# Out-projection superblocks: weight-difference blocks formed in a separate SBUF buffer, with earlier release of the raw staging slots

A Trainium2 kernel in raw Bass, reviewed for correctness before it was run.

## The reference

~~~python
import math
import jax, jax.numpy as jnp
from jax import lax
import numpy as np
D_MODEL = 2048
BATCH = 1
SEQ = 256
DEPTH = 1
HEAD_DIM = 128
A_Q_HEADS = 8
A_KV_HEADS = 2
A_WINDOW = 128
A_BLOCK = 128
B_HEADS = 8
GRID_W = 64
B_WIN_R = 8
B_WIN_C = 16
B_QBLK_R = 8
B_QBLK_C = 16
D_FF = 5632
MACARON_W = 0.5
RMS_EPS = 1e-6
NEG_INF = -1e30
A_Q_W = A_Q_HEADS * HEAD_DIM
A_KV_W = A_KV_HEADS * HEAD_DIM
B_W = B_HEADS * HEAD_DIM
IN_PROJ_W = A_Q_W + 2 * A_KV_W + 3 * B_W + 2 * D_MODEL
kernel_name = "hybrid_window_gqa_natten2d_macaron"
def rms_norm(x, g):
    xf = x.astype(jnp.float32)
    y = xf * lax.rsqrt(jnp.mean(xf * xf, axis=-1, keepdims=True) + RMS_EPS)
    return (y * g.astype(jnp.float32)).astype(x.dtype)
def swiglu_ffn(x, w_in, w_out):
    g, u = jnp.split(x @ w_in, 2, axis=-1)
    return (jax.nn.silu(g) * u) @ w_out
def alibi_slopes(n_heads):
    return np.array([2.0 ** (-8.0 * (i + 1) / n_heads) for i in range(n_heads)], dtype=np.float32)
def windowed_gqa(q, k, v, sink):
    b, s, hq, d = q.shape
    hkv = k.shape[2]
    grp = hq // hkv
    nb = s // A_BLOCK
    nshift = 1 + 2 * (A_WINDOW // A_BLOCK)
    span = nshift * A_BLOCK
    pad = ((0, 0), (A_WINDOW, A_WINDOW), (0, 0), (0, 0))
    kp = jnp.pad(k, pad)
    vp = jnp.pad(v, pad)
    kb = jnp.concatenate([kp[:, j * A_BLOCK: j * A_BLOCK + s].reshape(b, nb, A_BLOCK, hkv, d)
                          for j in range(nshift)], axis=2)
    vb = jnp.concatenate([vp[:, j * A_BLOCK: j * A_BLOCK + s].reshape(b, nb, A_BLOCK, hkv, d)
                          for j in range(nshift)], axis=2)
    qb = q.reshape(b, nb, A_BLOCK, hkv, grp, d)
    scores = jnp.einsum('bnqkgd,bnskd->bnkgqs', qb, kb).astype(jnp.float32) * (d ** -0.5)
    a = np.arange(A_BLOCK)[:, None]
    jj = np.arange(span)[None, :]
    absd = np.abs(a + A_WINDOW - jj).astype(np.float32)
    key_pos = np.arange(nb)[:, None, None] * A_BLOCK - A_WINDOW + jj[None]
    valid = (absd[None] <= A_WINDOW) & (key_pos >= 0) & (key_pos < s)
    slopes = alibi_slopes(hq).reshape(hkv, grp, 1, 1)
    bias = jnp.asarray(-slopes * absd[None, None])
    logits = jnp.where(jnp.asarray(valid)[None, :, None, None], scores + bias[None, None], NEG_INF)
    sink_l = jnp.broadcast_to(sink.astype(jnp.float32).reshape(1, 1, hkv, grp, 1, 1),
                              logits.shape[:-1] + (1,))
    p = jax.nn.softmax(jnp.concatenate([logits, sink_l], axis=-1), axis=-1)[..., :-1]
    out = jnp.einsum('bnkgqs,bnskd->bnqkgd', p.astype(v.dtype), vb)
    return out.reshape(b, s, hq * d)
def neighbourhood_attention_2d(q, k, v, rpb):
    b, s, h, d = q.shape
    rows = s // GRID_W
    kr = min(B_WIN_R, rows)
    kc = min(B_WIN_C, GRID_W)
    qr = math.gcd(rows, B_QBLK_R)
    qc = math.gcd(GRID_W, B_QBLK_C)
    lr = min(qr + kr - 1, rows)
    lc = min(qc + kc - 1, GRID_W)
    nrb = rows // qr
    ncb = GRID_W // qc
    rs = np.clip(np.arange(rows) - kr // 2, 0, rows - kr)
    cs = np.clip(np.arange(GRID_W) - kc // 2, 0, GRID_W - kc)
    key_rows = np.minimum(rs[::qr], rows - lr)[:, None] + np.arange(lr)
    key_cols = np.minimum(cs[::qc], GRID_W - lc)[:, None] + np.arange(lc)
    q_rows = np.arange(nrb)[:, None] * qr + np.arange(qr)
    q_cols = np.arange(ncb)[:, None] * qc + np.arange(qc)
    dr = key_rows[:, None, :] - q_rows[:, :, None]
    dc = key_cols[:, None, :] - q_cols[:, :, None]
    rstart = rs[q_rows][:, :, None]
    cstart = cs[q_cols][:, :, None]
    vr = (key_rows[:, None, :] >= rstart) & (key_rows[:, None, :] < rstart + kr)
    vc = (key_cols[:, None, :] >= cstart) & (key_cols[:, None, :] < cstart + kc)
    full = (nrb, ncb, qr, qc, lr, lc)
    valid = (vr[:, None, :, None, :, None] & vc[None, :, None, :, None, :]).reshape(nrb, ncb, qr * qc, lr * lc)
    ridx = np.broadcast_to(np.clip(dr + B_WIN_R - 1, 0, 2 * B_WIN_R - 2)[:, None, :, None, :, None], full)
    cidx = np.broadcast_to(np.clip(dc + B_WIN_C - 1, 0, 2 * B_WIN_C - 2)[None, :, None, :, None, :], full)
    ridx = ridx.reshape(nrb, ncb, qr * qc, lr * lc)
    cidx = cidx.reshape(nrb, ncb, qr * qc, lr * lc)
    bias = rpb.astype(jnp.float32)[:, ridx, cidx].transpose(1, 2, 0, 3, 4)
    def gather_blocks(t):
        t5 = t.reshape(b, rows, GRID_W, h, d)
        tr = jnp.take(t5, key_rows.reshape(-1), axis=1).reshape(b, nrb, lr, GRID_W, h, d)
        tb = jnp.take(tr, key_cols.reshape(-1), axis=3).reshape(b, nrb, lr, ncb, lc, h, d)
        return tb.transpose(0, 1, 3, 2, 4, 5, 6).reshape(b, nrb, ncb, lr * lc, h, d)
    qg = q.reshape(b, nrb, qr, ncb, qc, h, d).transpose(0, 1, 3, 2, 4, 5, 6).reshape(b, nrb, ncb, qr * qc, h, d)
    kg = gather_blocks(k)
    vg = gather_blocks(v)
    scores = jnp.einsum('bijqhd,bijkhd->bijhqk', qg, kg).astype(jnp.float32) * (d ** -0.5)
    logits = jnp.where(jnp.asarray(valid)[None, :, :, None], scores + bias[None], NEG_INF)
    p = jax.nn.softmax(logits, axis=-1)
    out = jnp.einsum('bijhqk,bijkhd->bijqhd', p.astype(v.dtype), vg)
    out = out.reshape(b, nrb, ncb, qr, qc, h * d).transpose(0, 1, 3, 2, 4, 5)
    return out.reshape(b, s, h * d)
def hybrid_mixer(u, w_in, b_gate, sink_a, rpb_b, w_up_a, w_up_b, w_out):
    b, s, _ = u.shape
    cuts = np.cumsum([A_Q_W, A_KV_W, A_KV_W, B_W, B_W, B_W, D_MODEL]).tolist()
    qa, ka, va, qb, kb, vb, ga, gb = jnp.split(u @ w_in, cuts, axis=-1)
    bga, bgb = jnp.split(b_gate, 2)
    ya = windowed_gqa(qa.reshape(b, s, A_Q_HEADS, HEAD_DIM),
                      ka.reshape(b, s, A_KV_HEADS, HEAD_DIM),
                      va.reshape(b, s, A_KV_HEADS, HEAD_DIM), sink_a) @ w_up_a
    yb = neighbourhood_attention_2d(qb.reshape(b, s, B_HEADS, HEAD_DIM),
                                    kb.reshape(b, s, B_HEADS, HEAD_DIM),
                                    vb.reshape(b, s, B_HEADS, HEAD_DIM), rpb_b) @ w_up_b
    m = jax.nn.sigmoid(ga + bga) * ya + jax.nn.sigmoid(gb + bgb) * yb
    return m @ w_out
def setup_inputs(seed: int = 0) -> dict:
    key = jax.random.key(seed)
    ks = jax.random.split(key, 20)
    f32 = jnp.float32
    def w(k, shape, fan_in):
        return jax.random.normal(k, shape, f32) * (fan_in ** -0.5)
    def gain(k):
        return 1.0 + 0.05 * jax.random.normal(k, (DEPTH, D_MODEL), f32)
    return {
        "x": jax.random.normal(ks[0], (BATCH, SEQ, D_MODEL), f32),
        "ffn1_pre_g": gain(ks[1]),
        "ffn1_w_in": w(ks[2], (DEPTH, D_MODEL, 2 * D_FF), D_MODEL),
        "ffn1_w_out": w(ks[3], (DEPTH, D_FF, D_MODEL), D_FF),
        "ffn1_post_g": gain(ks[4]),
        "mix_pre_g": gain(ks[5]),
        "w_in": w(ks[6], (DEPTH, D_MODEL, IN_PROJ_W), D_MODEL),
        "b_gate": 0.01 * jax.random.normal(ks[7], (DEPTH, 2 * D_MODEL), f32),
        "sink_a": jax.random.normal(ks[8], (DEPTH, A_Q_HEADS), f32),
        "rpb_b": 0.02 * jax.random.normal(ks[9], (DEPTH, B_HEADS, 2 * B_WIN_R - 1, 2 * B_WIN_C - 1), f32),
        "w_up_a": w(ks[10], (DEPTH, A_Q_W, D_MODEL), A_Q_W),
        "w_up_b": w(ks[11], (DEPTH, B_W, D_MODEL), B_W),
        "w_out": w(ks[12], (DEPTH, D_MODEL, D_MODEL), D_MODEL),
        "mix_post_g": gain(ks[13]),
        "ffn2_pre_g": gain(ks[14]),
        "ffn2_w_in": w(ks[15], (DEPTH, D_MODEL, 2 * D_FF), D_MODEL),
        "ffn2_w_out": w(ks[16], (DEPTH, D_FF, D_MODEL), D_FF),
        "ffn2_post_g": gain(ks[17]),
    }
def reference(x, ffn1_pre_g, ffn1_w_in, ffn1_w_out, ffn1_post_g, mix_pre_g, w_in, b_gate, sink_a,
              rpb_b, w_up_a, w_up_b, w_out, mix_post_g, ffn2_pre_g, ffn2_w_in, ffn2_w_out, ffn2_post_g):
    h = x
    for l in range(DEPTH):
        f1 = swiglu_ffn(rms_norm(h, ffn1_pre_g[l]), ffn1_w_in[l], ffn1_w_out[l])
        h = h + MACARON_W * rms_norm(f1, ffn1_post_g[l])
        mix = hybrid_mixer(rms_norm(h, mix_pre_g[l]), w_in[l], b_gate[l], sink_a[l], rpb_b[l],
                           w_up_a[l], w_up_b[l], w_out[l])
        h = h + rms_norm(mix, mix_post_g[l])
        f2 = swiglu_ffn(rms_norm(h, ffn2_pre_g[l]), ffn2_w_in[l], ffn2_w_out[l])
        h = h + MACARON_W * rms_norm(f2, ffn2_post_g[l])
    return h
_drawn_inputs = setup_inputs
def setup_inputs(seed=0):
    import zlib
    import numpy as np
    out = dict(_drawn_inputs(seed))
    spreads = {}
    factors = {'b_gate': 8.0, 'rpb_b': 6.602, 'ffn2_post_g': 3.582}
    for name, (base, spread) in spreads.items():
        noise = np.random.default_rng([zlib.crc32(name.encode()), seed]).standard_normal(out[name].shape)
        drawn = base * np.exp(spread * noise) if base else spread * noise
        out[name] = __import__('jax').numpy.asarray(drawn.astype(out[name].dtype))
    for name, factor in factors.items():
        out[name] = (out[name] * factor).astype(out[name].dtype)
    return out
~~~

## The kernel before

This version passed the check below.

Parts that the change does not touch are left out, as marked.

~~~python
import concourse.bass as bass
from concourse import mybir
import numpy as np
F32 = mybir.dt.float32
F32R = mybir.dt.float32r
ALU = mybir.AluOpType
ACT = mybir.ActivationFunctionType
AX = mybir.AxisListType
P = 128
SEQ = 256
TT = SEQ // P
D = 2048
DC = D // P
DFF = 5632
FC = DFF // P
NB = 512
QK_BLOCKS = 9
GATE_BLOCKS = 2 * D // NB
A_Q, A_KV, B_H = 8, 2, 8
HD = 128
SCALE = HD ** -0.5
GRID_W, ROWS = 64, SEQ // 64
RPB_C = 31
RPB_USED = 2 * ROWS - 1
PADW = 2 * GRID_W - 1
EPS = 1e-6
RAW = 4
WS = 8
SKEW = 8
UNITS = 24
LATE = 8
XT_PIECES = [(0, 1), (1, 1)] + [(c, 2) for c in range(2, DC, 2)]
RPB_FIRST = 32
RPB_EVERY = 36
WARM = 18
OUT_S = 4
S_OPS = 8
# ... lines 38 to 49 left out
OUT_PLACES = [placed(out_order(pair)) for pair in range(2)]
PAIR_OPS = 2 * FC + 4 * OUT_S
PAIR_PIECES = FC
SUMS_DONE = [max(o + S_OPS for side, k, o, p in places if side == 2) for places in OUT_PLACES]
A_DONE = [max(o + (S_OPS if side == 2 else 2) for side, k, o, p in places if side != 1) for places in OUT_PLACES]
OUT_DONE = [A_DONE[0], PAIR_OPS, PAIR_OPS + A_DONE[1], 2 * PAIR_OPS]
FOLD_AT = [SUMS_DONE[pair] + 8 for pair in range(2)]
EVAC_AT = [FOLD_AT[0] + 4, A_DONE[1] + 8]
EXTRA = 2 * PAIR_OPS - 4 * FC
FFN_IN_BLOCKS = 2 * DFF // NB
OUT_BLOCKS = D // NB
C_F1IN = 0
C_F1OUT = C_F1IN + FFN_IN_BLOCKS * DC
C_QKV = C_F1OUT + 2 * PAIR_OPS
C_GATE = C_QKV + QK_BLOCKS * DC
C_UP = C_GATE + GATE_BLOCKS * DC
C_WOUT = C_UP + OUT_BLOCKS * 2 * A_Q
C_F2IN = C_WOUT + OUT_BLOCKS * DC
C_F2OUT = C_F2IN + FFN_IN_BLOCKS * DC
C_END = C_F2OUT + 2 * PAIR_OPS
B_F1IN = 0
B_F1OUT = B_F1IN + FFN_IN_BLOCKS
B_QKV = B_F1OUT + OUT_BLOCKS
B_GATE = B_QKV + QK_BLOCKS
B_UP = B_GATE + GATE_BLOCKS
B_WOUT = B_UP + 2 * OUT_BLOCKS
B_F2IN = B_WOUT + OUT_BLOCKS
B_F2OUT = B_F2IN + FFN_IN_BLOCKS
B_END = B_F2OUT + OUT_BLOCKS
M_F1 = 0
M_MIX = FFN_IN_BLOCKS // 2
# ... lines 81 to 83 left out
Z_QK = Z_N1 + 1
Z_MIX = Z_QK + 7
Z_N2 = Z_MIX + OUT_BLOCKS
Z_F2 = Z_N2 + 1
QK_HEADS = [(0, 4), (4, 4), (8, 2), (10, 4), (14, 4), (18, 4), (22, 4)]
SLOPES = [2.0 ** (-8.0 * (i + 1) / A_Q) for i in range(A_Q)]
def freed_before(b):
    return b // 2 * TT
CROSSED = ([(0, c) for c in range(12)] + [(1, c) for c in range(12)] + [(0, c) for c in range(12, DC)]
           + [(1, c) for c in range(12, DC)])
def chunks_through(b):
    if b == B_QKV:
        return C_QKV + DC + SKEW
    if b in (B_WOUT, B_WOUT + 1):
        return C_WOUT + len(CROSSED) - 4 * (B_WOUT + 1 - b)
    for first_b, c_out in ((B_F2OUT, C_F2OUT), (B_F1OUT, C_F1OUT)):
        if first_b <= b < first_b + OUT_BLOCKS:
            return c_out + OUT_DONE[b - first_b]
    for first_b, first_c, chunks in ((B_F2IN, C_F2IN, DC), (B_WOUT, C_WOUT, DC), (B_UP, C_UP, 8),
                                     (B_QKV, C_QKV, DC), (B_F1IN, C_F1IN, DC)):
        if b >= first_b:
            return first_c + (b - first_b + 1) * chunks
def piece_of(c):
    return c // 2 if c < C_QKV else (c - EXTRA) // 2
def ops_through(piece):
    for c_out, first in ((C_F1OUT, C_F1OUT // 2), (C_F2OUT, piece_of(C_F2OUT))):
        if first <= piece < first + 2 * PAIR_PIECES:
            pair, p = divmod(piece - first, PAIR_PIECES)
            side, k, o, at = [x for x in OUT_PLACES[pair] if x[3] <= p][-1]
            return c_out + pair * PAIR_OPS + o + (S_OPS if side == 2 else 2)
    return 2 * piece + 2 + (EXTRA if piece >= piece_of(C_QKV) else 0)
def in_second_ring(c):
    return any(n - WS <= c < n or n + WS <= c < n + 2 * WS for n in (C_QKV, C_F2IN))
def slots_of(c):
    return 2 * WS if any(n - WS <= c < n + 2 * WS for n in (C_QKV, C_F2IN)) else WS
def roots_through(norm, t=0):
    return norm + norm // 2 + 1 + (t if norm % 2 else 0)
def unit_tile(u):
    if u < 2 * SKEW:
        return u % SKEW, range(u // SKEW, u // SKEW + 1)
    return u - SKEW, range(TT)
def layer_kernel(nc, x, ffn1_pre_g, ffn1_w_in, ffn1_w_out, ffn1_post_g, mix_pre_g, w_in, b_gate,
                 sink_a, rpb_b, w_up_a, w_up_b, w_out, mix_post_g, ffn2_pre_g, ffn2_w_in,
                 ffn2_w_out, ffn2_post_g, alibi_dist, natten_mask, x_turned, pre_gains, out):
    from contextlib import ExitStack
    ctx = ExitStack()
    with ctx:
        at = [((nc.sbuf_base + 31) // 32) * 32]
        def place(name, shape, dt, offset=None):
            size = int(np.prod(shape[1:])) * 4
            if offset is None:
                size = -(-size // 32) * 32
                offset = at[0]
                at[0] += size
            return nc.alloc_sbuf_tensor_at(name, shape, dt, offset=offset), offset
        h, _ = place("h", [P, TT, D], F32)
        XH, _ = place("XH", [P, DC, SEQ], F32R)
        XL, o_xl = place("XL", [P, DC, SEQ], F32R)
        MH, o_m = place("MH", [P, FC, SEQ], F32R)
        ML, _ = place("ML", [P, FC, SEQ], F32R)
        raw, _ = place("raw", [P, RAW, 2, NB], F32)
        WH, _ = place("WH", [P, WS, NB], F32R)
        WL, _ = place("WL", [P, WS, NB], F32R)
        tmp, o_tmp = place("tmp", [P, TT, NB], F32)
        YL, o_yl = place("YL", [P, 8, 2, SEQ], F32R)
        ident, _ = place("ident", [P, P], F32)
        gainT, _ = place("gainT", [P, 3 * DC], F32)
        sink, _ = place("sink", [P, A_Q], F32)
        ssq, _ = place("ssq", [P, 6, TT, OUT_BLOCKS], F32)
        ms, _ = place("ms", [P, 6, TT], F32)
        rstd, _ = place("rstd", [P, 6, TT], F32)
        neghalf, _ = place("neghalf", [P, TT], F32)
        smax, _ = place("smax", [P, 16, TT], F32)
        nmax, _ = place("nmax", [P, 16, TT], F32)
        psum_, _ = place("psum_", [P, 16, TT], F32)
# ... lines 159 to 163 left out
        QT, _ = place("QT", [P, 26, SEQ], F32, o); o += 26 * SEQ * 4
        V, _ = place("V", [P, TT, 10 * HD], F32, o); o += TT * 10 * HD * 4
        o_gates = o
        gates, _ = place("gates", [P, TT, 2 * D], F32, o); o += TT * 2 * D * 4
        biasB, _ = place("biasB", [P, B_H, TT, SEQ], F32, o)
        YH, _ = place("YH", [P, 8, 2, SEQ], F32R, o); o += 8 * 2 * SEQ * 4
        distA, _ = place("distA", [P, TT, SEQ], F32, o); o += TT * SEQ * 4
        o_mask = o
        maskB, _ = place("maskB", [P, TT, SEQ], F32, o); o += TT * SEQ * 4
        assert o == o_m + 2 * FC * SEQ * 4
        gp_mix, _ = place("gp_mix", [P, D], F32, o_gates)
        EH, _ = place("EH", [P, WS, NB], F32R, o_m)
        EL, _ = place("EL", [P, WS, NB], F32R, o_m + FC * SEQ * 4)
        prob = [place("prob_b", [P, TT, SEQ], F32)[0],
                place("prob_a", [P, TT, SEQ], F32, o_mask)[0]]
        Zprob, _ = place("Zprob", [P, 4 * TT * SEQ // 2], F32, o_tmp)
        Yprob = [place("Yprob0", [P, 4, TT * SEQ // 2], F32, o_yl + 12288)[0],
                 place("Yprob1", [P, 4, TT * SEQ // 2], F32, o_m)[0]]
        pscr = nc.dram_tensor("turned_probs", [P * 2 * TT * SEQ], F32)
        rpad, _ = place("rpad", [B_H * RPB_USED, PADW], F32, o_yl + 8192)
        xT, _ = place("xT", [P, DC, SEQ], F32, o_yl)
        Z, _ = place("Z", [P, TT, NB], F32, o_yl)
        Y, _ = place("Y", [P, TT, NB], F32, o_yl + 4096)
        Y2, _ = place("Y2", [P, TT, NB], F32, o_yl + 8192)
        Z2, _ = place("Z2", [P, TT, NB], F32, o_yl + 12288)
        X32, _ = place("X32", [P, 2, 2, SEQ], F32, o_yl + 8192)
        S32, _ = place("S32", [P, 2, 4, P], F32, o_yl + 12288)
        Zmix, _ = place("Zmix", [P, TT, NB], F32, o_m)
        Ymix, _ = place("Ymix", [P, TT, NB], F32, o_m + 4096)
        zscr = nc.dram_tensor("turned_blocks", [TT * P * NB], F32)
        zscr2 = nc.dram_tensor("turned_blocks2", [TT * P * NB], F32)
        rscr = nc.dram_tensor("rpb_padded", [B_H * RPB_USED * GRID_W * PADW], F32)
        acc = ctx.enter_context(nc.psum_tensor("acc", [P, 4, NB], F32))
        tp = ctx.enter_context(nc.psum_tensor("tp", [P, 4, NB], F32))
        def weight_hi(c):
            return (EH if in_second_ring(c) else WH)[:, c % WS, :]
        def weight_lo(c):
            return (EL if in_second_ring(c) else WL)[:, c % WS, :]
        def turned(u):
            return tp[:, u % 4, 0:len(unit_tile(u)[1]) * P]
        def unit_of(x, u):
            c, tiles = unit_tile(u)
            return x[:, c, tiles[0] * P:(tiles[-1] + 1) * P]
        def prob_turned(n, kt):
            return Yprob[n // 8][:, :, :].rearrange("p i (n t k s) -> p n k t i s", n=2, t=TT, k=TT)[:, n % 2, kt, :, :, :]
        def y_bank(n):
            return tp[:, 2 - n % 2, 0:SEQ]
        def by_tile(x):
            return x.rearrange("p (t i s) -> p t i s", t=TT, i=4)
# ... lines 213 to 219 left out
        def sem(name):
            return ctx.enter_context(nc.semaphore(name))
# ... lines 222 to 224 left out
        second_turned, second_stored, second_landed = map(sem, ["second_turned", "second_stored", "second_landed"])
        raw_landed = [sem(f"raw_landed{i}") for i in range(RAW)]
        gain_landed, sink_landed, post_gain_landed, gate_bias_landed, masks_landed = map(
            sem, ["gain_landed", "sink_landed", "post_gain_landed", "gate_bias_landed", "masks_landed"])
# ... lines 229 to 256 left out
        def _(sp):
            def store_blocks(z, units, di):
                sp.wait_ge(blocks_turned, TT * units + TT * di)
                sp.dma_start(zscr[:].rearrange("(t p f) -> p t f", t=TT, p=P), z[:, :, :]).then_inc(blocks_stored, 16)
            def fetch_blocks(y, units, di):
                sp.wait_ge(blocks_stored, 16 * units + 16 * di)
                for j in range(4):
                    src = bass.AP(zscr, j * P, [[NB, 32], [32 * NB, TT * 4], [1, P]])
                    sp.dma_start(y[32 * j:32 * j + 32, :, :].rearrange("p t (i f) -> p (t i) f", i=4), src).then_inc(blocks_landed, 16)
            def store_probs(g):
                sp.wait_ge(probs_turned, 2 * (g + 1))
                if g:
                    sp.wait_ge(probs_landed, 64 * g)
                sp.dma_start(pscr[:].rearrange("(p f) -> p f", p=P), Zprob[:, :]).then_inc(probs_stored, 16)
            def fetch_probs(g):
                sp.wait_ge(probs_stored, 16 * (g + 1))
                if g:
                    sp.wait_ge(y_done, 2 * g)
                row = 2 * TT * SEQ
                for j in range(4):
                    src = bass.AP(pscr, j * row // 4, [[row, 32], [32 * row, 4], [1, row // 4]])
                    sp.dma_start(Yprob[g // 4][32 * j:32 * j + 32, :, :], src).then_inc(probs_landed, 16)
            def load(chunk, weights, first, chunks, block, more=0, units=None, di=0, at=0, z=Z, y=Y, gap=4):
                for k in range(0, chunks, 2):
                    if units is not None and k == at:
                        store_blocks(z, units, di)
                    if units is not None and k == at + gap:
                        fetch_blocks(y, units, di)
                    piece = piece_of(chunk + k)
                    if piece >= RAW:
                        sp.wait_ge(lo_ready, ops_through(piece - RAW) + more)
                    src = weights[bass.ds(block, 1), first + k:first + k + 2, :, :].rearrange("b c p n -> p (b c) n")
                    sp.dma_start(raw[:, piece % RAW, :, :], src).then_inc(raw_landed[piece % RAW], 16)
            def store_second(n):
                sp.wait_ge(second_turned, TT * n)
                sp.dma_start(zscr2[:].rearrange("(t p f) -> p t f", t=TT, p=P), Z2[:, :, :]).then_inc(second_stored, 16)
            def fetch_second(n):
                sp.wait_ge(second_stored, 16 * n)
                for j in range(4):
                    src = bass.AP(zscr2, j * P, [[NB, 32], [32 * NB, TT * 4], [1, P]])
                    sp.dma_start(Y2[32 * j:32 * j + 32, :, :].rearrange("p t (i f) -> p (t i) f", i=4), src).then_inc(second_landed, 16)
            def load_piece(piece, weights, block, k):
                sp.wait_ge(lo_ready, ops_through(piece - RAW))
                src = weights[block:block + 1, k:k + 2, :, :].rearrange("b c p n -> p (b c) n")
                sp.dma_start(raw[:, piece % RAW, :, :], src).then_inc(raw_landed[piece % RAW], 16)
            def load_out(c_out, weights, units):
                for pair in range(2):
                    first = piece_of(c_out) + pair * PAIR_PIECES
                    for side, k, o, p in OUT_PLACES[pair]:
                        if pair == 0 and p == 8:
                            store_blocks(Z, units, 0)
                        if pair == 0 and p == 10:
                            fetch_blocks(Y, units, 0)
                        if side == 2:
                            load_piece(first + p, weights, 2 * pair, k)
                            load_piece(first + p + 1, weights, 2 * pair + 1, k)
                        else:
                            load_piece(first + p, weights, 2 * pair + side, k)
            def enter(n, c0, weights, other, units):
                load(c0, weights, 0, SKEW, 0)
                load(c0 + SKEW, weights, 0, SKEW, other)
                load(c0 + DC, weights, SKEW, 2, 0)
# ... lines 319 to 324 left out
                load(c0 + DC + SKEW, weights, SKEW, SKEW, other)
            def ffn(c_in, c_out, wi, wo, z0, begun=0):
                if begun:
                    load(c_in + begun, wi, begun - DC, 2 * DC - begun, DFF // NB)
# ... lines 329 to 331 left out
                load(c_in + 2 * DC, wi, 0, DC, 1)
                with sp.Fori(1, last) as i:
                    load(c_in + DC, wi, 0, DC, i + DFF // NB, i * (2 * DC), z0, i)
                    load(c_in + 2 * DC, wi, 0, DC, i + 1, i * (2 * DC))
                load(c_out - DC, wi, 0, DC, 2 * DFF // NB - 1, 0, z0 + last)
                load_out(c_out, wo, z0 + last + 1)
            def load_xT(i):
                c, k = XT_PIECES[i]
                sp.dma_start(xT[:, c:c + k, :], x_turned[c // 2, :, 0:k, :]).then_inc(xT_landed[i], 16)
            def load_chunk(c):
                done = raw_landed[c // 2] if c % 2 else even_landed[c // 2]
                sp.dma_start(raw[:, c // 2, c % 2, :], W1I[0, c, :, :]).then_inc(done, 16)
            load_xT(0)
            load_chunk(0)
# ... lines 346 to 357 left out
            for j in range(2):
                sp.dma_start(h[:, :, j * NB:(j + 1) * NB], x_tiles[:, :, j * NB:(j + 1) * NB]).then_inc(x_landed[j], 16)
                load(C_F1IN + 12 + 2 * j, W1I, 12 + 2 * j, 2, 0)
            for j in range(2, 4):
                sp.dma_start(h[:, :, j * NB:(j + 1) * NB], x_tiles[:, :, j * NB:(j + 1) * NB]).then_inc(x_landed[j], 16)
                load(C_F1IN + DC + 2 * j - 4, W1I, 2 * j - 4, 2, DFF // NB)
            ffn(C_F1IN, C_F1OUT, W1I, W1O, Z_F1, DC + 4)
# ... lines 365 to 398 left out
            for t in range(TT):
                for j in range(OUT_BLOCKS):
                    sp.wait_ge(h_ready, (2 * TT + t) * OUT_BLOCKS + j + 1)
                    sp.dma_start(out_tiles[:, t, j * NB:(j + 1) * NB], h[:, t, j * NB:(j + 1) * NB]).then_inc(stored, 16)
            sp.wait_ge(stored, 16 * TT * OUT_BLOCKS)
        @block.gpsimd
        def _(pool):
# ... lines 406 to 430 left out
            pool.wait_ge(pad_stored, 16 * B_H)
            pool.wait_ge(chunk_done, C_F1OUT)
            pool.dma_start(gp_ffn[:, :], ffn1_post_g.broadcast_to([P, D])).then_inc(post_gain_landed, 16)
            for t in range(TT):
# ... lines 435 to 458 left out
            inverse_root(4)
            pool.wait_ge(chunk_done, C_F2OUT)
            pool.dma_start(gp_ffn[:, :], ffn2_post_g.broadcast_to([P, D])).then_inc(post_gain_landed, 16)
            for t in range(TT):
                inverse_root_of(5, t)
        @block.scalar
        def _(act):
            def split_hi(c, more=0):
                if c in (0, 2):
                    act.wait_ge(even_landed[c // 2], 16)
                elif c % 2 == 0 or c in (1, 3):
                    act.wait_ge(raw_landed[piece_of(c) % RAW], 16 * (piece_of(c) // RAW + 1) + more * (16 // (2 * RAW)))
                if c >= WS:
                    act.wait_ge(chunk_done, c - slots_of(c) + 1 + more)
                act.activation(weight_hi(c), raw[:, piece_of(c) % RAW, c % 2, :], ACT.Copy).then_inc(hi_ready, 1)
            def piece_hi(op, piece):
                act.wait_ge(raw_landed[piece % RAW], 16 * (piece // RAW + 1))
                for i in range(2):
                    act.wait_ge(chunk_done, op + i - slots_of(op + i) + 1)
                    act.activation(weight_hi(op + i), raw[:, piece % RAW, i, :], ACT.Copy).then_inc(hi_ready, 1)
            def super_hi(op, pa, s):
                pb = pa + 1
                piece_hi(op, pa)
                act.wait_ge(raw_landed[pb % RAW], 16 * (pb // RAW + 1))
                act.wait_ge(chunk_done, op + 2 - WS + 1)
                act.activation(weight_hi(op + 2), raw[:, pb % RAW, 1, :], ACT.Copy).then_inc(hi_ready, 2)
                act.wait_ge(t_ready, 3 * s + 1)
                for i, (p, at) in enumerate(((pa, 0), (pb, 0))):
                    act.wait_ge(chunk_done, op + 4 + i - WS + 1)
                    act.activation(weight_hi(op + 4 + i), raw[:, p % RAW, at, :], ACT.Copy).then_inc(hi_ready, 1)
                act.wait_ge(t_ready, 3 * s + 3)
                for i, (p, at) in enumerate(((pa, 1), (pb, 1))):
                    act.wait_ge(chunk_done, op + 6 + i - WS + 1)
                    act.activation(weight_hi(op + 6 + i), raw[:, p % RAW, at, :], ACT.Copy).then_inc(hi_ready, 1)
            def round_sums(n, m):
                act.wait_ge(sums_step, 5 * (OUT_S // 2 * n + m + 1))
                act.activation(XH[:, 4 * m:4 * m + 4, :], S32[:, :, :, :].rearrange("p k s t -> p (k s t)"),
                               ACT.Copy).then_inc(sums_hi, 1)
            def copy_first(c, n, pair):
                act.wait_ge(chunk_done, c + SUMS_DONE[pair])
                act.activation(fold[:, 2, :], tp[:, 0, :], ACT.Copy).then_inc(first_copied, 1)
            def folded_squares(b, norm, j, count):
                act.wait_ge(folded, count)
                out_squares(b, norm, j)
            def out_pair(c, b, norm, n, pair, z0):
                first = piece_of(c - pair * PAIR_OPS) + pair * PAIR_PIECES
                for side, k, o, p in OUT_PLACES[pair]:
                    if side == 2:
                        super_hi(c + o, first + p, 2 * OUT_S * n + OUT_S * pair + k // 2)
                    else:
                        piece_hi(c + o, first + p)
                    if pair == 0 and o == 10:
# ... lines 511 to 521 left out
            def first_hi(c):
                for i, (first, _) in enumerate(XT_PIECES):
                    if c == first:
                        act.wait_ge(xT_landed[i], 16)
                act.activation(XH[:, c, :], xT[:, c, :], ACT.Copy, scale=gainT[:, c:c + 1]).then_inc(xt_hi, 1)
            def normed_hi(n, u):
                c = unit_tile(u)[0]
# ... lines 529 to 539 left out
            def squares_before(norm, j, t):
                count = TT * OUT_BLOCKS * norm + TT * j + t
                if count >= TT:
                    act.wait_ge(squares_ready, count - TT + 1)
            def h_square(n, j, t):
                if n:
# ... lines 546 to 559 left out
            def fetched_hi(y, z, dst, first, di=0):
                act.wait_ge(blocks_landed, 64 * (z + 1) + 64 * di)
                for t in range(TT):
                    act.activation(dst[:, bass.ds(first, 4), t * P:(t + 1) * P].rearrange("p a (i s) -> p a i s", i=4),
                                   y[:, t, :].rearrange("p (i a s) -> p a i s", i=4, a=4), ACT.Copy).then_inc(mt_hi, 1)
            def out_squares(b, norm, j):
                act.wait_ge(chunk_done, chunks_through(b))
# ... lines 567 to 578 left out
            def enter(n, chunk, b_last):
# ... lines 580 to 600 left out
                for c in range(DC):
# ... lines 602 to 605 left out
                    if c == 4:
                        for a in range(4, LATE):
                            late_hi(n, a)
            def ffn(c_in, c_out, b_in, b_out, z0, norm, n):
                if n == 0:
                    for c in range(DC):
# ... lines 612 to 643 left out
            def copy_qt(q, first, k):
                act.wait_ge(blocks_landed, 64 * (Z_QK + q + 1))
                act.activation(QT[:, first:first + k, 0:P].rearrange("p a (i s) -> p a i s", i=4),
                               Y[:, 0, :].rearrange("p (i a s) -> p a i s", i=4, a=4)[:, 0:k, :, :], ACT.Copy).then_inc(qt_act, 1)
            def exps(n, hd, a_head):
                act.wait_ge(nmax_ready, n + 1)
# ... lines 650 to 654 left out
            def split_y_hi(n, hd, a):
                act.wait_ge(y_done, n + 1)
                act.activation(YH[:, hd, a, :], y_bank(n), ACT.Copy).then_inc(y_hi, 1)
            def sigmoids(u):
                for side in range(2):
# ... lines 660 to 666 left out
            act.wait_ge(ident_ready, 2)
            act.activation(neghalf[:, :], ident[:, 0:TT], ACT.Copy, scale=0.0, bias=-0.5).then_inc(consts_ready, 1)
            act.wait_ge(gain_landed, 16)
            ffn(C_F1IN, C_F1OUT, B_F1IN, B_F1OUT, Z_F1, 0, 0)
# ... lines 671 to 710 left out
            enter(2, C_F2IN, B_F2IN - 1)
            ffn(C_F2IN, C_F2OUT, B_F2IN, B_F2OUT, Z_F2, 4, 2)
            for t in range(TT):
                half_squares(B_END - 1, 5, t)
        @block.vector
        def _(dve):
            steps = [0]
            def done(ins):
                steps[0] += 1
                ins.then_inc(dve_step, 1)
                dve.wait_ge(dve_step, steps[0])
            def split_lo(c, more=0):
                dve.wait_ge(hi_ready, c + 1 + more)
                dve.tensor_tensor(weight_lo(c), raw[:, piece_of(c) % RAW, c % 2, :],
                                  weight_hi(c).bitcast(F32), ALU.subtract).then_inc(lo_ready, 1)
            def piece_lo(op, piece):
                for i in range(2):
                    dve.wait_ge(hi_ready, op + i + 1)
                    dve.tensor_tensor(weight_lo(op + i), raw[:, piece % RAW, i, :],
                                      weight_hi(op + i).bitcast(F32), ALU.subtract).then_inc(lo_ready, 1)
            def two_lo(op, two):
                at = op % WS
                dve.wait_ge(hi_ready, op + 2)
                dve.tensor_tensor(WL[:, at:at + 2, :], two, WH[:, at:at + 2, :].bitcast(F32), ALU.subtract).then_inc(lo_ready, 2)
            def super_lo(op, pa, s):
                a, b = pa % RAW, (pa + 1) % RAW
                left, right = [raw[:, min(a, b):max(a, b) + 1:abs(b - a), i, :][:, ::1 if a < b else -1, :] for i in range(2)]
                two_lo(op, raw[:, a, :, :])
                dve.wait_ge(hi_ready, op + 4)
                dve.tensor_tensor(weight_lo(op + 2), raw[:, b, 1, :], weight_hi(op + 2).bitcast(F32),
                                  ALU.subtract).then_inc(lo_ready, 2)
                dve.wait_ge(lo_ready, op + 4)
                dve.tensor_tensor(left, raw[:, b, :, :], left, ALU.subtract).then_inc(t_ready, 1)
                dve.wait_ge(t_ready, 3 * s + 1)
                dve.tensor_tensor(raw[:, b, 1, :], raw[:, b, 1, :], raw[:, a, 0, :], ALU.subtract).then_inc(t_ready, 1)
                dve.wait_ge(t_ready, 3 * s + 2)
                dve.tensor_tensor(raw[:, a, 1, :], raw[:, a, 1, :], raw[:, b, 1, :], ALU.subtract).then_inc(t_ready, 1)
                two_lo(op + 4, left)
                dve.wait_ge(t_ready, 3 * s + 3)
                two_lo(op + 6, right)
            def form_sums(n, m, m0):
                count = 5 * (OUT_S // 2 * n + m)
                dve.wait_ge(mt_lo, TT * (m0 + m + 1))
                dve.wait_ge(pad_stored, 16 * B_H)
                if count:
                    dve.wait_ge(sums_lo, OUT_S // 2 * n + m)
                dve.tensor_tensor(X32[:, :, :, :].rearrange("p k c s -> p (k c) s"), MH[:, 4 * m:4 * m + 4, :].bitcast(F32),
                                  ML[:, 4 * m:4 * m + 4, :].bitcast(F32), ALU.add).then_inc(sums_step, 1)
                (a11, a21), (a12, a22) = [[X32[:, :, c, t * P:(t + 1) * P] for t in range(TT)] for c in range(2)]
                s1, s2, s3, s4 = [S32[:, :, s, :] for s in range(4)]
                for i, (o, x, y, op) in enumerate(((s1, a21, a22, ALU.add), (s2, s1, a11, ALU.subtract),
                                                   (s3, a11, a21, ALU.subtract), (s4, a12, s2, ALU.subtract))):
                    dve.wait_ge(sums_step, count + i + 1)
                    dve.tensor_tensor(o, x, y, op).then_inc(sums_step, 1)
            def split_sums(n, m):
                dve.wait_ge(sums_hi, OUT_S // 2 * n + m + 1)
                dve.tensor_tensor(XL[:, DC // 2 + 4 * m:DC // 2 + 4 * m + 4, :],
                                  S32[:, :, :, :].rearrange("p k s (c t) -> p (k s c) t", c=1).rearrange("p (a i) t -> p a (i t)", i=2),
                                  XH[:, 4 * m:4 * m + 4, :].bitcast(F32), ALU.subtract).then_inc(sums_lo, 1)
            def fold_products(c, n, pair):
                dve.wait_ge(first_copied, 2 * n + pair + 1)
# ... lines 772 to 814 left out
            def first_lo(c):
                dve.wait_ge(xt_hi, c + 1)
                dve.scalar_tensor_tensor(out=XL[:, c, :], in0=xT[:, c, :], scalar=gainT[:, c:c + 1],
                                         in1=XH[:, c, :].bitcast(F32), op0=ALU.mult, op1=ALU.subtract).then_inc(xt_lo, 1)
            def normed_lo(n, u):
                c = unit_tile(u)[0]
                dve.wait_ge(xt_hi, DC + UNITS * (n - 1) + u + 1)
                dve.scalar_tensor_tensor(out=unit_of(XL, u), in0=turned(u),
                                         scalar=gainT[:, n * DC + c:n * DC + c + 1], in1=unit_of(XH, u).bitcast(F32),
                                         op0=ALU.mult, op1=ALU.subtract).then_inc(xt_lo, 1)
            def turn_late(n, t, z, first, turned_sem):
                dve.wait_ge(h_ready, OUT_BLOCKS * TT * n)
                dve.transpose(z[:, t, :].rearrange("p (j a s) -> p a j s", j=4, a=4),
                              h[:, t, first:first + NB].rearrange("p (a j s) -> p a j s", a=4, j=4)).then_inc(turned_sem, 1)
            def late_lo(n, a):
                c = DC - LATE + a
                dve.wait_ge(xt_hi, DC + UNITS * (n - 1) + UNITS - LATE + a + 1)
                dve.scalar_tensor_tensor(out=by_tile(XL[:, c, :]), in0=late_turned(a),
                                         scalar=gainT[:, n * DC + c:n * DC + c + 1], in1=by_tile(XH[:, c, :].bitcast(F32)),
                                         op0=ALU.mult, op1=ALU.subtract).then_inc(xt_lo, 1)
            def mean_square(norm):
                done(dve.reduce_sum(ms[:, norm, :], ssq[:, norm, :, :], AX.X))
# ... lines 837 to 855 left out
            def fetched_lo(y, j, hi, lo, first, di=0):
                for t in range(TT):
                    dve.wait_ge(mt_hi, TT * j + t + 1 + TT * di)
                    dve.tensor_tensor(lo[:, bass.ds(first, 4), t * P:(t + 1) * P].rearrange("p a (i s) -> p a i s", i=4),
                                      y[:, t, :].rearrange("p (i a s) -> p a i s", i=4, a=4),
                                      hi[:, bass.ds(first, 4), t * P:(t + 1) * P].bitcast(F32).rearrange("p a (i s) -> p a i s", i=4),
                                      ALU.subtract).then_inc(mt_lo, 1)
            def times_post_gain(b, n, j, gp, weight, t):
                dve.wait_ge(post_gain_landed, 16 * (n + 1))
# ... lines 865 to 887 left out
            def enter(n, chunk, b_last, gp, weight):
# ... lines 889 to 921 left out
                for c in range(DC):
# ... lines 923 to 929 left out
                    if c == 7:
                        dve.wait_ge(squares_ready, TT * OUT_BLOCKS * (2 * n + 1))
                        mean_square(2 * n)
            def ffn(c_in, c_out, b_in, b_out, m0, norm, n):
                if n == 0:
                    for c in range(DC):
# ... lines 936 to 1001 left out
            def logits(n, hd, a_head):
# ... lines 1003 to 1013 left out
                if a_head:
                    dve.tensor_scalar(nmax[:, n, :], smax[:, n, :], sink[:, hd:hd + 1], -1.0, ALU.max, ALU.mult).then_inc(nmax_ready, 1)
                else:
                    dve.tensor_scalar(nmax[:, n, :], smax[:, n, :], -1.0, None, ALU.mult).then_inc(nmax_ready, 1)
# ... lines 1018 to 1031 left out
            def split_y_lo(n, hd, a):
                dve.wait_ge(y_hi, n + 1)
                dve.tensor_tensor(YL[:, hd, a, :], y_bank(n), YH[:, hd, a, :].bitcast(F32),
                                  ALU.subtract).then_inc(y_lo, 1)
            def mix_a(u):
                b = B_UP + 2 * u
# ... lines 1038 to 1132 left out
        def _(pe):
# ... lines 1134 to 1138 left out
            def chunk(c, b, hi, lo, first, last, more=0):
                pe.wait_ge(lo_ready, c + 1 + more)
                for t in range(TT):
                    mm = half(c, b, t, hi, lo, first, last)
# ... lines 1143 to 1148 left out
            def skewed_end(c0, b, chunks, hi, lo, n, again=False):
                for c in range(chunks - SKEW, chunks):
                    pe.wait_ge(lo_ready, c0 + c + 1)
                    mm = half(c0 + c, b, 0, hi[:, c, :], lo[:, c, :], c == 0, c == chunks - 1, again)
                mm.then_inc(half_done, 1)
# ... lines 1154 to 1158 left out
            def product(out, op, hi, lo, first, last):
                pe.wait_ge(lo_ready, op + 1)
                pe.matmul(out, hi, weight_hi(op), start=first, stop=False)
                pe.matmul(out, hi, weight_lo(op), start=False, stop=False)
                return pe.matmul(out, lo, weight_hi(op), start=False, stop=last)
            def superblock(op, b, q, hi, lo, ends):
# ... lines 1165 to 1169 left out
                product(tp[:, 0, :], op, h11, l11, first, last).then_inc(chunk_done, 1)
                product(acc[:, left, :], op + 1, h12, l12, False, ends[0]).then_inc(chunk_done, 1)
                product(acc[:, right, :], op + 2, sh[:, 3, :], sl[:, 3, :], first, ends[2]).then_inc(chunk_done, 2)
                product(tp[:, 3, :], op + 4, sh[:, 0, :], sl[:, 0, :], first, last).then_inc(chunk_done, 1)
                product(tp[:, 2, :], op + 5, sh[:, 2, :], sl[:, 2, :], first, last).then_inc(chunk_done, 1)
                product(acc[:, left + 1, :], op + 6, h22, l22, False, ends[1]).then_inc(chunk_done, 1)
                product(tp[:, 1, :], op + 7, sh[:, 1, :], sl[:, 1, :], first, last).then_inc(chunk_done, 1)
            def out_pair(c, b, n, pair, m0):
# ... lines 1178 to 1184 left out
                for side, k, o, p in OUT_PLACES[pair]:
# ... lines 1186 to 1202 left out
                    for i in range(2):
                        hi, lo = MH[:, k + i, :], ML[:, k + i, :]
                        pe.wait_ge(lo_ready, c + o + i + 1)
                        first = (side == 0 and o + i == a_first, o + i == (b_first if side else a_first))
                        for t in range(TT):
# ... lines 1208 to 1223 left out
            def first_block(c0, b):
                acc_free(b)
                pe.wait_ge(xt_hi, 1)
                pe.wait_ge(hi_ready, 1)
                for t in range(TT):
                    pe.matmul(acc[:, t, :], XH[:, 0, t * P:(t + 1) * P], weight_hi(c0), start=True, stop=False)
                pe.wait_ge(xt_lo, 1)
                for t in range(TT):
                    pe.matmul(acc[:, t, :], XL[:, 0, t * P:(t + 1) * P], weight_hi(c0), start=False, stop=False)
                pe.wait_ge(lo_ready, 1)
                for t in range(TT):
                    mm = pe.matmul(acc[:, t, :], XH[:, 0, t * P:(t + 1) * P], weight_lo(c0), start=False, stop=False)
# ... lines 1236 to 1239 left out
            def enter(n, c0, b):
                units = DC + UNITS * (n - 1)
                acc_free(b)
                for c in range(SKEW):
                    pe.wait_ge(xt_lo, units + c + 1)
                    pe.wait_ge(lo_ready, c0 + c + 1)
                    half(c0 + c, b, 0, XH[:, c, :], XL[:, c, :], c == 0, False)
                    if c % 2:
# ... lines 1248 to 1261 left out
                for c in range(SKEW, DC):
                    chunk(c0 + DC + c, b + 1, XH[:, c, :], XL[:, c, :], False, c == DC - 1)
            def ffn(c_in, c_out, b_in, b_out, m0, n):
                if n:
                    acc_free(b_in + 1)
# ... lines 1267 to 1355 left out
INPUTS = ["x", "ffn1_pre_g", "ffn1_w_in", "ffn1_w_out", "ffn1_post_g", "mix_pre_g", "w_in", "b_gate", "sink_a",
# ... lines 1357 to 1365 left out
def kernel(**inputs):
# ... lines 1367 to 1380 left out
    args = [nc.dram_tensor(n, a.shape, mybir.dt.from_np(a.dtype), kind="ExternalInput").ap() for n, a in arrays.items()]
    out = nc.dram_tensor("out_h", (1, SEQ, D), F32, kind="ExternalOutput").ap()
# ... lines 1383 to 1386 left out
~~~

## The change

The seven-product superblocks of the FFN out-projections need four differences of raw weight blocks. Those were formed in place in the `raw` ring, so vector had to finish its low-part splits first and the two staging slots stayed occupied to the end of the superblock. The change forms them in a new buffer, `T32`, laid over the half of `XH` that is idle during the out phase, and starts the first difference as soon as both pieces land. The raw slots are then released after four operations plus the three difference steps, so weight loads can run further ahead.

~~~diff
--- before.py
+++ after.py
@@ -109,10 +109,16 @@
     for c_out, first in ((C_F1OUT, C_F1OUT // 2), (C_F2OUT, piece_of(C_F2OUT))):
         if first <= piece < first + 2 * PAIR_PIECES:
             pair, p = divmod(piece - first, PAIR_PIECES)
             side, k, o, at = [x for x in OUT_PLACES[pair] if x[3] <= p][-1]
-            return c_out + pair * PAIR_OPS + o + (S_OPS if side == 2 else 2)
+            return c_out + pair * PAIR_OPS + o + (4 if side == 2 else 2)
     return 2 * piece + 2 + (EXTRA if piece >= piece_of(C_QKV) else 0)
+def supers_through(piece):
+    count = 0
+    for first in (C_F1OUT // 2, piece_of(C_F2OUT)):
+        for pair in range(2):
+            count += sum(side == 2 and first + pair * PAIR_PIECES + p <= piece for side, k, o, p in OUT_PLACES[pair])
+    return count
 def in_second_ring(c):
     return any(n - WS <= c < n or n + WS <= c < n + 2 * WS for n in (C_QKV, C_F2IN))
 def slots_of(c):
     return 2 * WS if any(n - WS <= c < n + 2 * WS for n in (C_QKV, C_F2IN)) else WS
@@ -136,9 +142,9 @@
                 offset = at[0]
                 at[0] += size
             return nc.alloc_sbuf_tensor_at(name, shape, dt, offset=offset), offset
         h, _ = place("h", [P, TT, D], F32)
-        XH, _ = place("XH", [P, DC, SEQ], F32R)
+        XH, o_xh = place("XH", [P, DC, SEQ], F32R)
         XL, o_xl = place("XL", [P, DC, SEQ], F32R)
         MH, o_m = place("MH", [P, FC, SEQ], F32R)
         ML, _ = place("ML", [P, FC, SEQ], F32R)
         raw, _ = place("raw", [P, RAW, 2, NB], F32)
@@ -187,8 +193,9 @@
         Y2, _ = place("Y2", [P, TT, NB], F32, o_yl + 8192)
         Z2, _ = place("Z2", [P, TT, NB], F32, o_yl + 12288)
         X32, _ = place("X32", [P, 2, 2, SEQ], F32, o_yl + 8192)
         S32, _ = place("S32", [P, 2, 4, P], F32, o_yl + 12288)
+        T32, _ = place("T32", [P, 4, NB], F32, o_xh + DC // 2 * SEQ * 4)
         Zmix, _ = place("Zmix", [P, TT, NB], F32, o_m)
         Ymix, _ = place("Ymix", [P, TT, NB], F32, o_m + 4096)
         zscr = nc.dram_tensor("turned_blocks", [TT * P * NB], F32)
         zscr2 = nc.dram_tensor("turned_blocks2", [TT * P * NB], F32)
@@ -296,8 +303,10 @@
                     src = bass.AP(zscr2, j * P, [[NB, 32], [32 * NB, TT * 4], [1, P]])
                     sp.dma_start(Y2[32 * j:32 * j + 32, :, :].rearrange("p t (i f) -> p (t i) f", i=4), src).then_inc(second_landed, 16)
             def load_piece(piece, weights, block, k):
                 sp.wait_ge(lo_ready, ops_through(piece - RAW))
+                if supers_through(piece - RAW):
+                    sp.wait_ge(t_ready, 3 * supers_through(piece - RAW))
                 src = weights[block:block + 1, k:k + 2, :, :].rearrange("b c p n -> p (b c) n")
                 sp.dma_start(raw[:, piece % RAW, :, :], src).then_inc(raw_landed[piece % RAW], 16)
             def load_out(c_out, weights, units):
                 for pair in range(2):
@@ -481,16 +490,12 @@
                 piece_hi(op, pa)
                 act.wait_ge(raw_landed[pb % RAW], 16 * (pb // RAW + 1))
                 act.wait_ge(chunk_done, op + 2 - WS + 1)
                 act.activation(weight_hi(op + 2), raw[:, pb % RAW, 1, :], ACT.Copy).then_inc(hi_ready, 2)
-                act.wait_ge(t_ready, 3 * s + 1)
-                for i, (p, at) in enumerate(((pa, 0), (pb, 0))):
+                for i in range(4):
+                    act.wait_ge(t_ready, 3 * s + (1, 1, 3, 3)[i])
                     act.wait_ge(chunk_done, op + 4 + i - WS + 1)
-                    act.activation(weight_hi(op + 4 + i), raw[:, p % RAW, at, :], ACT.Copy).then_inc(hi_ready, 1)
-                act.wait_ge(t_ready, 3 * s + 3)
-                for i, (p, at) in enumerate(((pa, 1), (pb, 1))):
-                    act.wait_ge(chunk_done, op + 6 + i - WS + 1)
-                    act.activation(weight_hi(op + 6 + i), raw[:, p % RAW, at, :], ACT.Copy).then_inc(hi_ready, 1)
+                    act.activation(weight_hi(op + 4 + i), T32[:, i, :], ACT.Copy).then_inc(hi_ready, 1)
             def round_sums(n, m):
                 act.wait_ge(sums_step, 5 * (OUT_S // 2 * n + m + 1))
                 act.activation(XH[:, 4 * m:4 * m + 4, :], S32[:, :, :, :].rearrange("p k s t -> p (k s t)"),
                                ACT.Copy).then_inc(sums_hi, 1)
@@ -733,22 +738,22 @@
                 dve.wait_ge(hi_ready, op + 2)
                 dve.tensor_tensor(WL[:, at:at + 2, :], two, WH[:, at:at + 2, :].bitcast(F32), ALU.subtract).then_inc(lo_ready, 2)
             def super_lo(op, pa, s):
                 a, b = pa % RAW, (pa + 1) % RAW
-                left, right = [raw[:, min(a, b):max(a, b) + 1:abs(b - a), i, :][:, ::1 if a < b else -1, :] for i in range(2)]
+                left = raw[:, min(a, b):max(a, b) + 1:abs(b - a), 0, :][:, ::1 if a < b else -1, :]
+                for p in (pa, pa + 1):
+                    dve.wait_ge(raw_landed[p % RAW], 16 * (p // RAW + 1))
+                dve.tensor_tensor(T32[:, 0:2, :], raw[:, b, :, :], left, ALU.subtract).then_inc(t_ready, 1)
                 two_lo(op, raw[:, a, :, :])
+                dve.wait_ge(t_ready, 3 * s + 1)
+                dve.tensor_tensor(T32[:, 3, :], raw[:, b, 1, :], T32[:, 0, :], ALU.subtract).then_inc(t_ready, 1)
                 dve.wait_ge(hi_ready, op + 4)
                 dve.tensor_tensor(weight_lo(op + 2), raw[:, b, 1, :], weight_hi(op + 2).bitcast(F32),
                                   ALU.subtract).then_inc(lo_ready, 2)
-                dve.wait_ge(lo_ready, op + 4)
-                dve.tensor_tensor(left, raw[:, b, :, :], left, ALU.subtract).then_inc(t_ready, 1)
-                dve.wait_ge(t_ready, 3 * s + 1)
-                dve.tensor_tensor(raw[:, b, 1, :], raw[:, b, 1, :], raw[:, a, 0, :], ALU.subtract).then_inc(t_ready, 1)
                 dve.wait_ge(t_ready, 3 * s + 2)
-                dve.tensor_tensor(raw[:, a, 1, :], raw[:, a, 1, :], raw[:, b, 1, :], ALU.subtract).then_inc(t_ready, 1)
-                two_lo(op + 4, left)
-                dve.wait_ge(t_ready, 3 * s + 3)
-                two_lo(op + 6, right)
+                dve.tensor_tensor(T32[:, 2, :], raw[:, a, 1, :], T32[:, 3, :], ALU.subtract).then_inc(t_ready, 1)
+                two_lo(op + 4, T32[:, 0:2, :])
+                two_lo(op + 6, T32[:, 2:4, :])
             def form_sums(n, m, m0):
                 count = 5 * (OUT_S // 2 * n + m)
                 dve.wait_ge(mt_lo, TT * (m0 + m + 1))
                 dve.wait_ge(pad_stored, 16 * B_H)
~~~

## The check

The check is the build for the chip, then a run in the instruction-level simulator with its race detector on. The run must end, and the outputs must be finite and agree with the reference within bounds. The ways it can end:

A. it passes
B. a data race: two accesses to the same memory (SBUF, PSUM or DRAM) that nothing orders, a PSUM bank conflict among them
C. a semaphore race: a wait that different increments can meet, or an increment or clear that is not ordered with a wait and can change what the wait sees
D. deadlock or hang: instructions wait on each other for ever, whether the build finds the cycle, the simulator stops, or the run times out
E. NaN or inf turns up in an output or on the way
F. wrong values: finite, but they differ from the reference by more than the check allows
G. a read of memory that was never written or still holds another tile's data, or an access out of bounds
H. the build refuses the kernel: no space, an operand or instruction that the hardware rules do not allow, or a check of the builder such as low-precision accumulation
I. the chip stops the program with an error

## The review, before the run

**Values.** The old in-place code left `raw[a,0]=b0-a0`, `raw[b,0]=b1-b0`, `raw[b,1]=b1-(b0-a0)` and `raw[a,1]=a1-raw[b,1]`.
- The new code gives `T32[0:2]=raw[b]-left`, which is (b0-a0, b1-b0). It then gives `T32[3]=b1-T32[0]` and `T32[2]=a1-T32[3]`.
- Scalar used to read pa0, pb0, pa1, pb1 for op+4 to op+7, and now reads `T32[:, i, :]` in that order. `two_lo` takes `T32[0:2]` and `T32[2:4]`, matching the old `left` and `right`. The arithmetic is unchanged.

**Placement.** `T32` is 4·512·4 = 8192 bytes and starts 8·256·4 bytes into `XH`, so it covers chunks 8 to 15 exactly.
- `round_sums` writes only `XH[0:8]`, and `split_sums` uses the upper half of `XL`. No visible code uses `XH[8:16]` during the out phase. `fold` is allocated in unseen lines.

**Last FFN-in reads of `XH` against the first `T32` write.** The first difference waits only for `raw_landed`, so the ordering must come from earlier vector waits.
- The piece before a superblock at op waited for `hi_ready` ≥ op. Scalar's last split there waited for `chunk_done` ≥ op-8.
- In pair 0, a place with o = 10 exists and the sums must be formed first, so the first superblock very likely has o ≥ 12. That gives `chunk_done` ≥ c+4, and PE has finished with `XH[8:16]`.
- The next norm rewrites `XH` only after the out products that consumed these splits.

**Raw ring.** `ops_through` now returns o+4 for both superblock pieces. By then `lo_ready` covers op, op+1 and the combined op+2, and through `hi_ready` it covers scalar's reads too.
- The differences also read raw. `load_piece` adds `t_ready >= 3 * supers_through(...)`, which counts the superblock whose pa equals the freed piece.
- `load` calls `ops_through` without the `t_ready` wait. The last eight ops of F1-out pair 1 use the second ring, which `two_lo` cannot address, so the last four pieces are ordinary. Their `lo_ready` already follows every difference.

**Counts.** There are three `t_ready` increments per superblock, with s running 0 to 7 and then 8 to 15.
- Vector's `raw_landed` thresholds equal those in `piece_hi`. The next increment of either semaphore follows the `t_ready` that vector itself raises.

**Deadlock.** The first difference needs both pieces, and their loads depend only on older pieces.
- Scalar's op+7 waits for `chunk_done` ≥ op, which earlier operations supply. No cycle appears.

**Dropped `t_ready >= 3*s+3` on vector.** `two_lo(op+6)` waits for `hi_ready` ≥ op+8. Scalar reached that only after waiting for 3s+3, so the read of `T32[2]` is ordered.

**`T32` between superblocks.** Scalar's reads are closed by the `hi_ready` ≥ op+8 wait. Write-after-write on each `T32` block is closed by the `t_ready` and `hi_ready` chain.

What remains is vector against itself. `two_lo(op+4)` and `two_lo(op+6)` read `T32`, and the next superblock's first difference overwrites `T32[0:2]`. No direct wait on `lo_ready` separates them.
- With g ordinary ops between superblocks, the inherited order is `chunk_done` ≥ op+g. It covers `two_lo(op+4)` only from g ≥ 5, so three ordinary pieces. With three pieces, the second `raw_landed` wait also covers it.
- With a smaller gap, only in-order execution on vector protects it. Reading before a later instruction's write is natural on one in-order engine, so values should survive.
- The old code did wait on its own semaphore for this kind of hazard (`dve.wait_ge(lo_ready, op + 4)`, and `sums_lo` in `form_sums`). The detector may therefore demand such an edge. `out_order` is not shown, so the gap is unknown.

This reuse deserves the least trust.

**Build.** All three operands of the first difference are [128, 2, 512] F32. The reversed `left` view was already accepted, and overlapping placements are common here. Every `T32` block is written before it is read.

Chances: A 0.60, B 0.25, C 0.03, D 0.04, E 0.01, F 0.03, G 0.02, H 0.01, I 0.01.

Forecast: A

## The result

The version passed the check. It also gave the right result on a Trainium2 chip.

## Which parts matter

Each of these was run through the same check:

- the change without its part at lines 300 to 300 (from `src = weights[block:block + 1, k:k + 2, :, :].rearrange("b c p n -> p `) of the kernel before: failed with a data race ("RaceCondition: Single-core race (core 0) / WRITE(raw_54) without proper synchronization with prior op READ(raw_54) which is DVE instruction #466, but this WRITE is only synchronized with DVE instructions through #465. The current op is SDMA packets on HWDGE queue of SP (qSPDynamicHW) engines 0,1,2,3,4,5,6,7,8,9,10,11,12,13,14,15 (#257 on engine 0). / Prior Instruction I-5303 : DVE TensorTensor wait:S[t_ready]>=2 out=[dt.float32@T32_96_set+1024:[[2048, 128], [1, 512]]] in=[dt.float32@raw_54_set+512:[[4096, 128], [1, 512]], dt.float32@T32_96_set+1536:[[204")
- the change without its part at lines 485 to 492 (from `act.wait_ge(t_ready, 3 * s + 1)`) of the kernel before: failed with a data race ("RaceCondition: Single-core race (core 0) / WRITE(raw_54) without proper synchronization with prior op READ(raw_54) which is Activation instruction #442, but this WRITE is only synchronized with Activation instructions through #441. The current op is SDMA packets on HWDGE queue of SP (qSPDynamicHW) engines 0,1,2,3,4,5,6,7,8,9,10,11,12,13,14,15 (#257 on engine 0). / Prior Instruction I-2309 : ACT Activation wait:S[chunk_done]>=365 out=[dt.float32r@WH_55_set+2048:[[4096, 128], [1, 512]]] in=[dt.float32@raw_54_set:[[4096, 128], [1, 512]], 0, 1, 0] func=Activ")
- the change without its part at lines 737 to 750 (from `left, right = [raw[:, min(a, b):max(a, b) + 1:abs(b - a), i, :][:, ::1`) of the kernel before: read memory that it had not written, or went out of bounds ("RuntimeError: Attempt to read data for sbuf tensor T32_96 (id: 53) accessed memory that's potentially conflicting with /   - XH_50 (line 144, ")

## Why

**Raw ring: decided by runs.** The first release condition is now `c_out + pair * PAIR_OPS + o + (4 if side == 2 else 2)`. Vector raises `lo_ready` to op+4 with the combined split of op+2. The `hi_ready` wait before that split also covers scalar's reads of `raw`.

One vector read of `raw` comes later: `dve.tensor_tensor(T32[:, 2, :], raw[:, a, 1, :], T32[:, 3, :], ALU.subtract)`. The added `sp.wait_ge(t_ready, 3 * supers_through(piece - RAW))` orders it.
- Without that wait the check reports the refill of `raw` against vector instruction #466, ordered only through #465.
- The instruction printed waits for `t_ready` ≥ 2, writes T32 at +1024 and reads T32 at +1536. That is this subtract with s = 0, one vector instruction past what `lo_ready` covers.

**Scalar must leave `raw` early: decided by a run.** Scalar now reads `T32[:, i, :]` for op+4 to op+7. With the old reads of `raw` put back, the same refill raced with activation #442, ordered only through #441.
- Its wait `chunk_done>=365` gives op+4 = 372, so op = 368, which is `C_F1OUT` (22·16 = 352) plus 16.
- Eight ordinary pieces ahead give piece 176 + 8 = 184, in slot 0. That fits the read at offset 0 of `raw`.

**T32 over XH.** With o = 16, the split of op 367 follows scalar's wait for `chunk_done` ≥ 360. All 352 FFN-in chunks are therefore done before the first T32 write. `round_sums` writes only `XH[0:8]`.

With the old `super_lo` put back, nothing wrote T32, and the simulator refused the read as conflicting with `XH_50`. The aliasing is therefore watched, and the passing version writes each block before reading it.

**Order inside a superblock.** T32[3] waits for 3s+1 and T32[2] for 3s+2. The dropped wait for 3s+3 before `two_lo(op + 6, T32[:, 2:4, :])` is not missed. That call waits for `hi_ready` ≥ op+8, which scalar reaches only after its own wait for 3s+3.

T32[2] is also formed before `two_lo(op + 4, ...)`. Put after `two_lo(op + 6, ...)`, vector would wait for a `hi_ready` that scalar withholds until 3s+3, which is a deadlock (not run).

**Loads that use `load`.** They have no `t_ready` wait. The last eight ops of F1-out use the second ring, while `two_lo` addresses only `WL` and `WH`, so the last four pieces must be ordinary. Their `lo_ready` follows the earlier differences.

**Values.** The subtractions have the same operands and order as before: b0−a0, b1−b0, b1−(b0−a0) and a1 minus that. The bits going into the splits should not change.

**Not settled.** The next superblock's first difference overwrites T32[0:2], which vector itself read in `two_lo(op + 4, ...)`. With three or more ordinary pieces between, semaphores order the two. With fewer, no wait in the code shown orders them, which leaves vector's queue order.

`out_order` is not shown, and no run removed or narrowed this. The pass means that the gap suffices, that a wait in lines left out orders the two, or that the detector accepts queue order for a write after the same engine's read.

## On a chip

The result states that this version was also right on a Trainium2 chip, so the main question is answered, though nothing shown says how many runs that rests on. The page "VectorE: DVE Perf Modes" of the Trainium skill warns that the drain between Vector instructions does not make a same-engine read-after-write safe. In `super_lo` each vector read of T32 comes after a wait that covers its write, and nothing shown settles a write over T32 that only vector's queue order separates from vector's own earlier read.

## The review in hindsight

The forecast was right. The step that decided it was the raw ring: "The differences also read raw. `load_piece` adds `t_ready >= 3 * supers_through(...)`". The run without that wait failed on exactly such a read, one vector instruction past the `lo_ready` cover. The review also followed the dropped wait for 3s+3 through scalar's `hi_ready`, and saw why plain `load` needs no `t_ready` wait after F1-out.

Two places stayed open in it. The first superblock was placed at "very likely has o ≥ 12". The race message from the run with scalar's part left out now gives o = 16, which supports the inference.

The reuse of T32 between superblocks was the part the review said deserves the least trust. The arithmetic there, three ordinary pieces for a semaphore order, holds up. The pass shows that no race is reported, but not which of the explanations applies.

## What to carry to other kernels

When a staging slot is released earlier, list every remaining reader of it on every engine, and find for each the semaphore step that comes after its last read. Here one vector subtract past the `lo_ready` count was enough for a race with the next load, and so were scalar's copies left on the old buffer. When intermediate results move to a new buffer, move producer and consumer together: a consumer moved alone reads whatever the aliased memory held before.
